# A change to a kernel

A Trainium2 kernel in Tile for eight cores. Each change is traced through the code before it is run; then its result is given, and at the end why.

## The inputs

From the reference program:

~~~python
D_MODEL = 1024
BATCH = 1
SEQ = 512
DEPTH = 2
DEC_BATCH = 1
DEC_SEQ = 256
PAST_LEN = 128
RMS_EPS = 1e-6
HEAD_DIM = 64
NEG_INF = -1e30
A_PATTERNS = ((128, 1), (512, 4), (2048, 16))
A_GROUPS = 3
A_HEADS_PER_GROUP = 4
A_HEADS = A_GROUPS * A_HEADS_PER_GROUP
A_BLOCK = 64
A_IN = 3 * A_HEADS * HEAD_DIM
A_OUT = A_HEADS_PER_GROUP * HEAD_DIM
T5_BUCKETS = 32
T5_MAX_DISTANCE = 1024
B_HEADS = 12
B_Q_RANK = 384
B_KV_RANK = 256
B_NOPE = 64
B_ROPE = 32
B_V = 64
B_IN = B_Q_RANK + B_KV_RANK + B_ROPE
B_OUT = B_HEADS * B_V
B_QBLOCK = 128
ROPE_THETA = 10000.0
EVEN_IN = A_IN + B_IN
EVEN_OUT = A_OUT + B_OUT
GRID_W = 64
C_HEADS = 16
C_WIN_ROWS = 8
C_WIN_COLS = 16
C_COL_BLOCK = 16
C_KEY_COLS = C_COL_BLOCK + C_WIN_COLS
C_IN = 3 * C_HEADS * HEAD_DIM
C_OUT = C_HEADS * HEAD_DIM
N_EXPERTS = 16
EXPERT_FF = 1024
CAPACITY_FACTOR = 2
N_EVEN = (DEPTH + 1) // 2
N_ODD = DEPTH // 2
kernel_name = "hybrid_dilated_mla_natten_ec_moe_encoder"
_drawn_inputs = setup_float32
def setup_float32(seed: int = 0) -> dict:
    key = jax.random.key(0)
    ks = jax.random.split(key, 24)
    def nrm(k, shape, scale):
        return jax.random.normal(k, shape, jnp.float32) * scale
    def gain(k, shape):
        return 1.0 + 0.02 * jax.random.normal(k, shape, jnp.float32)
    return {
        "x_prompt": jax.random.normal(ks[0], (BATCH, SEQ, D_MODEL), jnp.float32),
        "x_sample": jax.random.normal(ks[1], (DEC_BATCH, DEC_SEQ, D_MODEL), jnp.float32),
        "ln_mix_g": gain(ks[2], (DEPTH, D_MODEL)),
        "w_in_even": nrm(ks[3], (N_EVEN, D_MODEL, EVEN_IN), D_MODEL ** -0.5),
        "g_qa": gain(ks[4], (N_EVEN, B_Q_RANK)),
        "w_qb": nrm(ks[5], (N_EVEN, B_Q_RANK, B_HEADS * (B_NOPE + B_ROPE)), B_Q_RANK ** -0.5),
        "g_kva": gain(ks[6], (N_EVEN, B_KV_RANK)),
        "w_kvb": nrm(ks[7], (N_EVEN, B_KV_RANK, B_HEADS * (B_NOPE + B_V)), B_KV_RANK ** -0.5),
        "t5_table": nrm(ks[8], (T5_BUCKETS, A_HEADS), 0.2),
        "w_out_even": nrm(ks[9], (N_EVEN, EVEN_OUT, D_MODEL), EVEN_OUT ** -0.5),
        "w_in_odd": nrm(ks[10], (N_ODD, D_MODEL, C_IN), D_MODEL ** -0.5),
        "rpb": nrm(ks[11], (N_ODD, C_HEADS, 2 * C_WIN_ROWS - 1, 2 * C_WIN_COLS - 1), 0.2),
        "w_out_odd": nrm(ks[12], (N_ODD, C_OUT, D_MODEL), C_OUT ** -0.5),
        "ln_ffn_g": gain(ks[13], (DEPTH, D_MODEL)),
        "router": nrm(ks[14], (DEPTH, D_MODEL, N_EXPERTS), D_MODEL ** -0.5),
        "w_gate": nrm(ks[15], (DEPTH, N_EXPERTS, D_MODEL, EXPERT_FF), D_MODEL ** -0.5),
        "w_up": nrm(ks[16], (DEPTH, N_EXPERTS, D_MODEL, EXPERT_FF), D_MODEL ** -0.5),
        "w_down": nrm(ks[17], (DEPTH, N_EXPERTS, EXPERT_FF, D_MODEL), EXPERT_FF ** -0.5),
        "final_g": gain(ks[18], (D_MODEL,)),
    }
def setup_float32(seed=0):
    import zlib
    import numpy as np
    out = dict(_drawn_inputs(seed))
    spreads = {}
    factors = {'ln_mix_g': 3.587,
     'g_qa': 7.273,
     'g_kva': 5.216,
     't5_table': 2.775,
     'final_g': 8.403,
     'ln_ffn_g': 5.22}
    for name, (base, spread) in spreads.items():
        noise = np.random.default_rng([zlib.crc32(name.encode()), seed]).standard_normal(out[name].shape)
        drawn = base * np.exp(spread * noise) if base else spread * noise
        out[name] = __import__('jax').numpy.asarray(drawn.astype(out[name].dtype))
    for name, factor in factors.items():
        out[name] = (out[name] * factor).astype(out[name].dtype)
    return out
def setup_inputs():
    return {k: jnp.asarray(v).astype(jnp.bfloat16) for k, v in setup_float32(0).items()}
~~~

## The kernel

This version passes the check below. Parts that the changes do not touch are left out, as marked.

~~~python
import math
import numpy as np
import ml_dtypes
import concourse.bass as bass
from concourse import mybir
F32 = mybir.dt.float32
BF = mybir.dt.bfloat16
H16 = mybir.dt.float16
ACTF = mybir.ActivationFunctionType
ALU = mybir.AluOpType
AX = mybir.AxisListType
RG = [list(range(8))]
NEG = -8.0e30
EPS = 1e-6
BFN = ml_dtypes.bfloat16
def input_shard_spec():
    c = ("core_a", "core_b", "hbm")
    j = ("core_a", "core_b")
    return {
        "w_gate": (None, c, None, None),
        "w_up": (None, c, None, None),
        "w_down": (None, c, None, None),
        "w_qb": (None, None, j),
        "w_kvb": (None, None, j),
        "rpb": (None, c, None, None),
    }
def t5_bucket(rel):
    half = 16
    max_exact = 8
    n = np.abs(rel)
    large = max_exact + (
        np.log(np.maximum(n, 1) / max_exact) / np.log(1024 / max_exact) * (half - max_exact)
    ).astype(np.int32)
    large = np.minimum(large, half - 1)
    return (np.where(rel > 0, half, 0) + np.where(n < max_exact, n, large)).astype(np.int32)
def make_consts():
    C = {}
# ... lines 38 to 41 left out
    iota = np.tile(np.arange(64, dtype=np.float32)[None], (128, 1))
# ... lines 43 to 49 left out
    J = np.eye(128, dtype=np.float32)[::-1]
# ... lines 51 to 88 left out
        for vi in range(4):
# ... lines 90 to 103 left out
def kernel(tc, ins, outs):
    nc = tc.nc
    V, S, G = nc.vector, nc.scalar, nc.gpsimd
# ... lines 107 to 109 left out
        def matmul(*a, **k):
            i = nc.tensor.matmul(*a, **k)
            return tc.keep_in_program_order(i) if strict[0] else i
        @staticmethod
        def transpose(*a, **k):
            i = nc.tensor.transpose(*a, **k)
            return tc.keep_in_program_order(i) if strict[0] else i
    C = make_consts()
# ... lines 118 to 121 left out
    ctr = [0]
    def act(out, in_, func=ACTF.Copy, bias=0.0, scale=1.0, accum=None):
        kw = {}
        if accum is not None:
            kw["accum_out"] = accum
        return S.activation(out, in_, func, bias=bias, scale=scale, **kw)
    def flip(out, in_):
        ctr[0] ^= 1
        if ctr[0]:
            V.tensor_copy(out=out, in_=in_)
        else:
            act(out, in_)
    from contextlib import ExitStack
    ctx = ExitStack()
    with ctx:
        pool = lambda name, bufs=1, **kw: ctx.enter_context(tc.tile_pool(name=name, bufs=bufs, **kw))
        cp = pool("const")
        W = pool("wts", 2)
        L = pool("big", 2)
        sm = pool("small", 2)
        ps = pool("ps", 4, space=bass.MemoryType.PSUM)
        ps2 = pool("ps2", 2, space=bass.MemoryType.PSUM)
        dr = pool("dram", 1, space=bass.MemoryType.DRAM)
        def P1(shape, dt=F32, name="p1"):
            return ps.tile(shape, dt, name=name, tag="p1")
        cf = cp.tile([128, 193], F32, name="cf")
        cb = cp.tile([128, 544], BF, name="cb")
        ch = cp.tile([128, 704], H16, name="chh")
        xo = cp.tile([96, 1024], BF, name="xo")
        xp, xs = ins["x_prompt"], ins["x_sample"]
        ones = cp.tile([128, 1], BF, name="ones")
        V.memset(ones[:], 1.0)
        bulk = []
        def load(out, in_, lim=2, after=None):
            d = nc.sync.dma_start(out=out, in_=in_)
            deps = [after] if after is not None else []
            if len(bulk) >= lim:
                deps.append(bulk[-lim])
            for t in deps:
                tc.add_manual_dep(
                    d.ins, t.ins.name,
                    mybir.DependencyInfo(mybir.DependencyClass.Sync, mybir.DependencyReason.DATA), reason="bulk load pacing",
                )
            bulk.append(d)
            return d
# ... lines 167 to 174 left out
        ep = early.enter_context(tc.tile_pool(name="early", bufs=1))
        at = early.enter_context(tc.tile_pool(name="attn", bufs=2))
        eP = early.enter_context(tc.tile_pool(name="earlyP", bufs=1))
        phase = early.enter_context(ExitStack())
        eA = phase.enter_context(tc.tile_pool(name="earlyA", bufs=1))
        nc.scalar.dma_start(out=cb[:], in_=dcon["bf"][:, :])
        grow = cp.tile([64, 128], BF, name="grow")
# ... lines 182 to 191 left out
        identb, Jb, tri = cb[:, 0:128], cb[:, 128:256], cb[:, 256:384]
# ... lines 193 to 195 left out
        wB = eA.tile([128, 8, 672], BF, name="wB")
# ... lines 197 to 199 left out
        rk = eA.tile([96, 32], F32, name="rk")
        nc.scalar.dma_start(out=rk[:], in_=dcon["rk"][bass.ds(pid, 1)].rearrange("o p c -> (o p) c"))
        xl = eA.tile([128, 6, 1024], BF, name="xl")
# ... lines 203 to 212 left out
        wA = eP.tile([128, 8, 576], BF, name="wA")
# ... lines 214 to 219 left out
        def rstd_of(src, n, name, ssq_scale=1.0, cols=None):
            p = src.shape[0]
            junk = sm.tile([128, 1024], BF, name="junk_" + name, tag="jk")
            ssq = sm.tile([p, 1], F32, name="ssq_" + name, tag="ssq", bufs=4)
            act(junk[:p, : src.shape[1]], src, ACTF.Square, scale=ssq_scale, accum=ssq[:])
            return rstd_from(ssq, n, name)
        def rstd_from(ssq, n, name):
            sh = list(ssq.shape)
            t = sm.tile(sh, F32, name="ms_" + name, tag="ms%d" % sh[1], bufs=4)
            V.tensor_scalar(out=t[:], in0=ssq[:], scalar1=1.0 / n, scalar2=EPS, op0=ALU.mult, op1=ALU.add)
            r = sm.tile(sh, F32, name="rs_" + name, tag="rs%d" % sh[1], bufs=4)
            G.tensor_tensor(out=r[:], in0=t[:], in1=mhalf[: sh[0]].to_broadcast(sh) if sh[1] > 1 else mhalf[: sh[0]], op=ALU.pow)
            return r
        def gain_row(src):
            t = cp.tile([96, 1024], BF, name="gbc", tag="gbc", bufs=2)
            nc.sync.dma_start(out=t[:], in_=bass.AP(src.tensor, src.offset, [[0, 96], [1, 1024]]))
            return t
        wqb = eA.tile([128, 3, 288], BF, name="wqb")
        nc.sync.dma_start(out=wqb[:], in_=ins["w_qb"][0].rearrange("(k p) n -> p k n", p=128))
        wqx = ep.tile([128, 3, 3, 128], BF, name="wqx")
        wq4 = wqb[:].rearrange("p k (h d) -> p k h d", d=96)
        G.tensor_copy(out=wqx[:, :, :, 0:96], in_=wq4)
        G.tensor_copy(out=wqx[:, :, :, 96:112], in_=wq4[:, :, :, 80:96])
        G.tensor_copy(out=wqx[:, :, :, 112:128], in_=wq4[:, :, :, 64:80])
        wkvb = ep.tile([128, 2, 384], BF, name="wkvb")
# ... lines 245 to 248 left out
        rq = ep.tile([128, 384], F32, name="rq")
        nc.sync.dma_start(out=rq[64:128], in_=dcon["rq"][bass.ds(par, 1)].rearrange("o p c -> (o p) c"))
        t5c = eA.tile([33, 3], BF, name="t5c")
# ... lines 252 to 257 left out
        ohc = eA.tile([33, 2048], BF, name="ohc")
# ... lines 259 to 261 left out
        rtb = cp.tile([128, 2, 8, 16], BF, name="rtb")
# ... lines 263 to 266 left out
        gT = cp.tile([128, 64], F32, name="gT")
        gps = P1([128, 64], BF, name="gps")
        PE.transpose(gps[:], grow[:, :], identb[:64, :64])
        V.tensor_copy(out=gT[:], in_=gps[:])
        xoT = P1([128, 8, 96], BF, name="xoT")
        for k in range(8):
            PE.transpose(xoT[:, k], xo[:, k * 128 : (k + 1) * 128], identb[:96, :96])
        xof = eA.tile([128, 8, 96], F32, name="xof")
        V.tensor_tensor(out=xof[:], in0=xoT[:], in1=gT[:, 0:8].unsqueeze(2).to_broadcast([128, 8, 96]), op=ALU.mult)
        xoh = eA.tile([128, 8, 96], BF, name="xoh")
        xol = eA.tile([128, 8, 96], BF, name="xol")
        act(xoh[:], xof[:])
        G.tensor_tensor(out=xol[:], in0=xof[:], in1=xoh[:], op=ALU.subtract)
        r0 = rstd_of(xo[:], 1024, "x0")
        latp = ps2.tile([96, 1024], F32, name="latp", tag="p2")
        for c0, c1, o0 in ((0, 384, 0), (384, 672, 512)):
            for k in range(8):
                for hl, t in enumerate((xoh, xol)):
                    PE.matmul(
                        latp[:, o0 : o0 + c1 - c0], lhsT=t[:, k], rhs=wB[:, k, c0:c1],
                        start=(k == 0 and hl == 0), stop=(k == 7 and hl == 1),
                    )
        cq_ps, ckv_ps, kr_ps = latp[:, 0:384], latp[:, 512:768], latp[:, 768:800]
        rqn = rstd_of(cq_ps, 384, "cq", r0[:])
        rkn = rstd_of(ckv_ps, 256, "ckv", r0[:])
        rr = sm.tile([96, 2], F32, name="rr")
        V.tensor_tensor(out=rr[:, 0:1], in0=rqn[:], in1=r0[:], op=ALU.mult)
        V.tensor_tensor(out=rr[:, 1:2], in0=rkn[:], in1=r0[:], op=ALU.mult)
        latn = eA.tile([96, 768], F32, name="latn")
        act(latn[:, 0:384], cq_ps, scale=rr[:, 0:1])
        V.tensor_scalar(out=latn[:, 384:640], in0=ckv_ps, scalar1=rr[:, 1:2], scalar2=None, op0=ALU.mult)
        krn = sm.tile([96, 32], F32, name="krn")
        V.tensor_scalar(out=krn[:], in0=kr_ps, scalar1=r0[:], scalar2=None, op0=ALU.mult)
        V.memset(latn[:, 640:704], 0.0)
        V.memset(latn[:, 736:768], 0.0)
        ta = sm.tile([96, 16], F32, name="ta")
        tb = sm.tile([96, 16], F32, name="tb")
        G.tensor_tensor(out=ta[:], in0=krn[:, 0:16], in1=rk[:, 0:16], op=ALU.mult)
        G.tensor_tensor(out=tb[:], in0=krn[:, 16:32], in1=rk[:, 16:32], op=ALU.mult)
        G.tensor_tensor(out=latn[:, 704:720], in0=ta[:], in1=tb[:], op=ALU.subtract)
        G.tensor_tensor(out=ta[:], in0=krn[:, 16:32], in1=rk[:, 0:16], op=ALU.mult)
        G.tensor_tensor(out=tb[:], in0=krn[:, 0:16], in1=rk[:, 16:32], op=ALU.mult)
        G.tensor_tensor(out=latn[:, 720:736], in0=ta[:], in1=tb[:], op=ALU.add)
        xTh = L.tile([128, 8, 768], BF, name="xTh", tag="L")
        xTl = eP.tile([128, 8, 768], BF, name="xTl")
        for k in range(8):
            tp = P1([128, 768], BF, name="tp")
            for t in range(6):
                PE.transpose(tp[:, t * 128 : (t + 1) * 128], xl[:, t, k * 128 : (k + 1) * 128], identb)
            act(xTh[:, k], tp[:], scale=gT[:, k : k + 1])
            V.scalar_tensor_tensor(out=xTl[:, k], in0=tp[:], scalar=gT[:, k : k + 1], in1=xTh[:, k], op0=ALU.mult, op1=ALU.subtract)
        ssx = eP.tile([128, 6], F32, name="ssx")
        for t in range(6):
            jk = sm.tile([128, 1024], BF, name="jk", tag="jk")
            act(jk[:], xl[:, t], ACTF.Square, accum=ssx[:, t : t + 1])
        rsx = rstd_from(ssx, 1024, "xl")
        def projA(out, wsl, t0, n):
            for k in range(8):
                for hl, t in enumerate((xTh, xTl)):
                    PE.matmul(out, lhsT=wsl(k), rhs=t[:, k, t0 : t0 + n], start=(k == 0 and hl == 0), stop=(k == 7 and hl == 1))
        aqs = ep.tile([128, 3, 384], BF, name="aqs")
        akh = ep.tile([128, 4, 384], BF, name="akh")
        akl = ep.tile([128, 4, 384], BF, name="akl")
        def put_q(src, lo, g):
            me, ot = slice(lo, lo + 64), slice(64 - lo, 128 - lo)
            t = eP.tile([128, 384], F32, name="tqk", tag="tqk", bufs=2)
            V.tensor_tensor(out=t[me], in0=src, in1=rbc[me, 0:384], op=ALU.mult)
            act(aqs[me, g], t[me])
            V.tensor_tensor(out=aqs[ot, g], in0=t[me], in1=aqs[me, g], op=ALU.subtract)
        def put_k(src, lo, g, R):
            me, ot = slice(lo, lo + 64), slice(64 - lo, 128 - lo)
            t = eP.tile([128, 384], F32, name="tqk", tag="tqk", bufs=2)
            V.tensor_tensor(out=t[me], in0=src, in1=R[me], op=ALU.mult)
            act(akh[me, g], t[me])
            V.tensor_tensor(out=akl[me, g], in0=t[me], in1=akh[me, g], op=ALU.subtract)
            G.tensor_copy(out=akh[ot, g], in_=akh[me, g])
            G.tensor_copy(out=akl[ot, g], in_=akl[me, g])
        pA0 = P1([128, 384], name="pA")
        projA(pA0[:], lambda k: wA[:, k, 0:128], 0, 384)
        lsrc = eA.tile([128, 6, 2, 96], BF, name="lsrc")
        for h in range(2):
# ... lines 348 to 351 left out
            ltf = eA.tile([128, 3, 96], F32, name="ltf", bufs=1)
            n = 3 if h == 0 else 2
            V.tensor_tensor(
                out=ltf[:, 0:n], in0=lt[:, 0:n],
                in1=gT[:, 8 + 3 * h : 8 + 3 * h + n].unsqueeze(2).to_broadcast([128, n, 96]), op=ALU.mult,
            )
            if h == 1:
                V.tensor_copy(out=ltf[:, 2], in_=lt[:, 2])
            act(lsrc[:, 3 * h : 3 * h + 3, 0], ltf[:])
            V.tensor_tensor(out=lsrc[:, 3 * h : 3 * h + 3, 1], in0=ltf[:], in1=lsrc[:, 3 * h : 3 * h + 3, 0], op=ALU.subtract)
        lat = L.tile([128, 8, 6, 2, 96], BF, name="lat", tag="L")
        with tc.collective(replica_groups=RG, shared_outs=[lat[:]], sems=1) as cc:
            (rs,) = cc.sems
            cc.remote_dma_broadcast_einops(
                lat[:].rearrange("p r a b t -> p r (a b t)"), lsrc[:].rearrange("p a b t -> p (a b t)"),
                remote_sem=rs, repeat="R p f -> S p R f",
            )
            cc.wait_inc(rs, 16, acquire=[lat[:]])
        pA = P1([128, 384], name="pA")
        projA(pA[:], lambda k: wA[:, k, 128:256], 0, 384)
        rbc = eP.tile([128, 768], F32, name="rbc")
        rp = ps2.tile([128, 2, 512], F32, name="rp", tag="p2")
        for t in range(6):
            PE.matmul(rp[:, t // 3, t % 3 * 128 : t % 3 * 128 + 128], lhsT=rsx[:, t : t + 1].to_broadcast([128, 128]), rhs=identf, start=True, stop=True)
        for h in range(2):
            flip(rbc[:, h * 384 : (h + 1) * 384], rp[:, h, 0:384])
        R0 = rbc[:, 0:384]
        put_q(pA0[0:64], 0, 0)
# ... lines 380 to 389 left out
        vdr = dr.tile([1, 2048], BF, name="vdr")
        for vi, g in enumerate((0, 0, 1, 2)):
            vp = P1([1, 512], F32, name="vp")
            PE.matmul(vp[:], lhsT=t5c[:, g : g + 1], rhs=ohc[:, vi * 512 : (vi + 1) * 512], start=True, stop=True)
            vrow = eA.tile([1, 512], BF, name="vrow", bufs=2)
            V.tensor_copy(out=vrow[:], in_=vp[:])
            nc.gpsimd.dma_start(out=vdr[:, vi * 512 : (vi + 1) * 512], in_=vrow[:])
        mast = ep.tile([128, 4, 384], BF, name="mast")
        for vi in range(4):
            base = vdr[0:1, vi * 512 + 1 : vi * 512 + 2]
            hank = bass.AP(base.tensor, base.offset, [[1, 128], [1, 384]])
            nc.gpsimd.dma_start(out=mast[:, vi], in_=hank)
        rtf = cp.tile([128, 2, 8, 16], F32, name="rtf")
        G.tensor_tensor(
            out=rtf[:], in0=rtb[:],
            in1=gT[:, 13:29].rearrange("p (l k) -> p l k", l=2).unsqueeze(3).to_broadcast([128, 2, 8, 16]), op=ALU.mult,
        )
        def softmax(sp, u, w, scale):
            mx = sm.tile([128, 3], F32, name="mx", tag="mxa", bufs=4)
            V.tensor_reduce(out=mx[:, 0:u], in_=sp, axis=AX.X, op=ALU.max)
            nb = sm.tile([128, 3], F32, name="nb", tag="nba", bufs=4)
            V.tensor_scalar(out=nb[:, 0:u], in0=mx[:, 0:u], scalar1=-scale, scalar2=None, op0=ALU.mult)
            pf = at.tile([128, 1024], F32, name="pf", tag="pf")
            den = sm.tile([128, 3], F32, name="den", tag="dena", bufs=4)
            for i in range(u):
                act(pf[:, i * w : (i + 1) * w], sp[:, i], ACTF.Exp, bias=nb[:, i : i + 1], scale=scale, accum=den[:, i : i + 1])
            rd = sm.tile([128, 3], F32, name="rd", tag="rda", bufs=4)
            V.reciprocal(out=rd[:, 0:u], in_=den[:, 0:u])
            ph = at.tile([128, 1024], H16, name="ph", tag="ph")
            hw = u * w // 2
            for lo, hi in [(i * w, (i + 1) * w) for i in range(u)]:
                sc = rd[:, lo // w : lo // w + 1]
                if lo < hw:
                    V.tensor_scalar(out=ph[:, lo : min(hi, hw)], in0=pf[:, lo : min(hi, hw)], scalar1=sc, scalar2=None, op0=ALU.mult)
                if hi > hw:
                    m = max(lo, hw)
                    G.tensor_scalar(out=ph[:, m:hi], in0=pf[:, m:hi], scalar1=sc, scalar2=1.0, op0=ALU.mult, op1=ALU.mult)
            return ph, u, w
        def transp(ph, u, w):
            pt = P1([128, 1024], H16, name="pt")
            for c in range(u * w // 128):
                PE.transpose(pt[:, c * 128 : (c + 1) * 128], ph[:, c * 128 : (c + 1) * 128], ch[:, 0:128])
            pts = at.tile([128, 1024], H16, name="pts", tag="pts")
            hw = u * w // 2
            act(pts[:, 0:hw], pt[:, 0:hw])
            V.tensor_copy(out=pts[:, hw : 2 * hw], in_=pt[:, hw : 2 * hw])
            return pts
        osrc = ep.tile([128, 2, 8, 2, 48], BF, name="osrc")
        def put_o(op, n, outs_):
            lo = at.tile([64, 384], F32, name="olo", tag="olo", bufs=1)
            of = at.tile([64, 384], F32, name="of", tag="of", bufs=1)
            oh = at.tile([64, 384], BF, name="oh", tag="oh", bufs=1)
            act(lo[:, 0:n], op[64:128])
            V.tensor_tensor(out=of[:, 0:n], in0=op[0:64], in1=lo[:, 0:n], op=ALU.add)
            act(oh[:, 0:n], of[:, 0:n])
            for cs, dst, view in outs_:
                G.tensor_copy(out=dst(0), in_=view(oh[:, cs]))
                V.tensor_tensor(out=dst(1), in0=view(of[:, cs]), in1=view(oh[:, cs]), op=ALU.subtract)
        def scores_a(b):
            sp = ps2.tile([128, 1024], F32, name="sp", tag="p2")
            nk = 256 if b < 2 else 128
            m0 = (128, 0, 128)[b]
            k0 = 0 if b < 2 else 256
            q0 = b * 128
            for vi, (qg, kg) in enumerate(((0, 0), (0, 3), (1, 1), (2, 2))):
                o = sp[:, vi * nk : (vi + 1) * nk]
                PE.matmul(o, lhsT=Jb, rhs=mast[:, vi, m0 : m0 + nk], start=True, stop=False)
                PE.matmul(o, lhsT=aqs[:, qg, q0 : q0 + 128], rhs=akh[:, kg, k0 : k0 + nk], start=False, stop=False)
                PE.matmul(o, lhsT=aqs[:, qg, q0 : q0 + 128], rhs=akl[:, kg, k0 : k0 + nk], start=False, stop=True)
            return softmax(sp[:, 0 : 4 * nk].unsqueeze(1), 1, 4 * nk, 0.125)
        def pv_a(b, pts):
            nt = 2 if b < 2 else 1
            tl = [0, 1] if b < 2 else [2]
            op = P1([128, 128], name="op")
            for c in range(4 * nt):
                vi, x_ = divmod(c, nt)
                t = tl[x_]
                v_ = (vA[:, t, 0], vA[:, t + 3, 0], vA[:, t, 1], vA[:, t, 2])[vi]
                PE.matmul(op[:], lhsT=v_.rearrange("p l d -> p (l d)"), rhs=pts[:, c * 128 : (c + 1) * 128], start=(c == 0), stop=(c == 4 * nt - 1))
            put_o(op[:], 128, [(
                slice(0, 128), lambda hl, b=b: osrc[0:64, 1, :, hl, 16 * b : 16 * b + 16].rearrange("p r (g i) -> p g r i", i=8),
                lambda o: o.rearrange("p (g r i) -> p g r i", g=2, r=8),
            )])
        vA = ep.tile([128, 6, 3, 2, 64], H16, name="vA")
        def v_a(t):
            n = 192 if t < 3 else 64
            pv = P1([128, 192], name="pv")
            for k in range(8):
                for hl, x_ in enumerate((xTh, xTl)):
                    PE.matmul(pv[:, 0:n], lhsT=x_[:, k, t * 128 : (t + 1) * 128], rhs=wA[:, k, 384 : 384 + n], start=(k == 0 and hl == 0), stop=(k == 7 and hl == 1))
            ng = n // 64
            pvg = pv[:, 0:n].rearrange("p (g d) -> p g d", d=64)
            act(vA[:, t, 0:ng, 0], pvg, scale=rsx[:, t : t + 1])
            V.scalar_tensor_tensor(out=vA[:, t, 0:ng, 1], in0=pvg, scalar=rsx[:, t : t + 1], in1=vA[:, t, 0:ng, 0], op0=ALU.mult, op1=ALU.subtract)
        phase.close()
        eB = early.enter_context(tc.tile_pool(name="earlyB", bufs=1, reuse_waits="tile"))
        latq = eB.tile([128, 6, 384], BF, name="latq")
        for (t0, n, o0) in ((0, 32, 0), (64, 16, 256)):
# ... lines 488 to 491 left out
        latk = eB.tile([128, 4, 768], BF, name="latk")
# ... lines 493 to 495 left out
        qB = eB.tile([96, 3, 384], F32, name="qB")
        kB = eB.tile([96, 3, 768], F32, name="kB")
        vB = eB.tile([128, 6, 3, 2, 64], H16, name="vB")
        for h in range(3):
# ... lines 500 to 503 left out
            t1 = at.tile([96, 384], F32, name="t1", bufs=1)
            t2 = at.tile([96, 384], F32, name="t2", bufs=1)
# ... lines 506 to 508 left out
        for o0, n, tsl in ((512, 256, slice(64, 96)), (0, 512, slice(0, 64))):
# ... lines 510 to 523 left out
        wo0 = W.tile([128, 8, 1024], BF, name="wo0", tag="w")
# ... lines 525 to 533 left out
        def load_expert(layer, e, which, after=None):
            nload[0] += 1
            wp = W if nload[0] in (1, 6, 7, 12, 13) else W2
            t = wp.tile([128, 8, 1024], BF, name="w_%s%d%d" % (which, layer, e), tag="w")
            src = ins["w_" + which][layer, e].rearrange("(k p) f -> p k f", p=128)
            for q in range(4):
                load(out=t[:, 2 * q : 2 * q + 2], in_=src[:, 2 * q : 2 * q + 2], after=after if q < 2 else None)
            wt[(layer, e, which)] = t
# ... lines 542 to 544 left out
        def scores_b(u):
            sp = ps2.tile([128, 1024], F32, name="spb", tag="p2")
            if u == 0:
                for h in range(3):
                    PE.matmul(sp[:, h * 256 : (h + 1) * 256], lhsT=qB[:, h, 256:384], rhs=kB[:, h, 512:768], start=True, stop=True)
                return softmax(sp[:, 0:768].rearrange("p (u w) -> p u w", w=256), 3, 256, scB)
            for b in range(2):
                PE.matmul(sp[:, b * 512 : (b + 1) * 512], lhsT=qB[:, u - 1, b * 128 : b * 128 + 128], rhs=kB[:, u - 1, 0:512], start=True, stop=True)
            return softmax(sp[:].rearrange("p (u w) -> p u w", w=512), 2, 512, scB)
        def pv_b(u, pts):
            op = P1([128, 384], name="op")
            ov = []
            if u == 0:
                for h in range(3):
                    for c in range(2):
                        cc_ = 2 * h + c
                        PE.matmul(op[:, h * 128 : (h + 1) * 128], lhsT=vB[:, 4 + c, h].rearrange("p l d -> p (l d)"), rhs=pts[:, cc_ * 128 : (cc_ + 1) * 128], start=(c == 0), stop=(c == 1))
                    hp, c_ = hrow(h)
                    ov.append((slice(h * 128, (h + 1) * 128), lambda hl, hp=hp, c_=c_: osrc[hp, c_, :, hl, 32:48], lambda o: o.rearrange("p (r i) -> p r i", r=8)))
                put_o(op[:], 384, ov)
                return
            h = u - 1
            for b in range(2):
                for c in range(4):
                    cc_ = 4 * b + c
                    PE.matmul(op[:, b * 128 : (b + 1) * 128], lhsT=vB[:, c, h].rearrange("p l d -> p (l d)"), rhs=pts[:, cc_ * 128 : (cc_ + 1) * 128], start=(c == 0), stop=(c == 3))
            hp, c_ = hrow(h)
            put_o(op[:, 0:256], 256, [(slice(0, 256), lambda hl: osrc[hp, c_, :, hl, 0:32], lambda o: o.rearrange("p (r i) -> p r i", r=8))])
# ... lines 573 to 589 left out
        ph3 = scores_b(3)
        pt2 = transp(*ph2)
        v_a(3)
        pv_b(2, pt2)
        oall = eB.tile([128, 2, 8, 2, 48], BF, name="oall")
        with tc.collective(replica_groups=RG, shared_outs=[oall[:]], sems=2) as cc:
            for c in range(2):
                if c == 1:
# ... lines 598 to 602 left out
                    pv_b(3, pt3)
                    ta0 = transp(*pa0)
                    pa2 = scores_a(2)
                    pv_a(0, ta0)
                    ta1 = transp(*pa1)
                    pv_a(1, ta1)
                    pv_a(2, transp(*pa2))
                cc.remote_dma_broadcast_einops(
                    oall[:, c].rearrange("p r c t -> p r (c t)"), osrc[:, c].rearrange("p r c t -> p r (c t)"),
                    remote_sem=cc.sems[c], rearrange="R p S f -> S p R f",
                )
            for c in range(2):
                cc.wait_inc(cc.sems[c], 16, acquire=[oall[:, c]])
        strict[0] = False
        oT = eB.tile([128, 2, 4, 2, 96], BF, name="oT")
        for c in range(2):
            oav = oall[:, c].rearrange("p (j s) l t -> p s j l t", s=2)
            oTv = oT[:, c].rearrange("p j l (t s) -> p s j l t", s=2)
            V.tensor_copy(out=oTv[:, 0], in_=oav[:, 0])
            act(oTv[:, 1], oav[:, 1])
        xr = cp.tile([96, 1024], F32, name="xr")
        pos_ = [P1([96, 512], name="po") for _ in range(2)]
        for c in range(2):
            for n in range(2):
                for j in range(4):
                    for hl in range(2):
                        PE.matmul(
                            pos_[n][:], lhsT=oT[:, c, j, hl], rhs=wo0[:, 2 * j + c, n * 512 : (n + 1) * 512],
                            start=(c == 0 and j == 0 and hl == 0), stop=(c == 1 and j == 3 and hl == 1),
                        )
        for n in range(2):
            V.tensor_tensor(out=xr[:, n * 512 : (n + 1) * 512], in0=xo[:, n * 512 : (n + 1) * 512], in1=pos_[n][:], op=ALU.add)
# ... lines 635 to 637 left out
        wC = lp.tile([128, 8, 3, 128], BF, name="wC")
        rb = lp.tile([2, 512], BF, name="rb")
        rb8 = lp.tile([2, 512], BF, name="rb8")
        rdr = dr.tile([2, 512], BF, name="rdr")
        mp = lp.tile([128, 2, 8, 48], BF, name="mp")
        msm = lp.tile([128, 2, 2, 4, 64], BF, name="msm")
        bmp = lp.tile([128, 3, 2, 8, 32], BF, name="bmp")
        bms = lp.tile([128, 2, 2, 4, 64], BF, name="bms")
# ... lines 646 to 668 left out
        def rstd_x(name):
            ss = sm.tile([96, 2], F32, name="ss_" + name, tag="ssx2", bufs=2)
            for n in range(2):
                junk = sm.tile([128, 1024], BF, name="junk_" + name, tag="jk")
                act(junk[:96, 0:512], xr[:, n * 512 : (n + 1) * 512], ACTF.Square, scale=1.0 / 32, accum=ss[:, n : n + 1])
            t = sm.tile([96, 1], F32, name="ms_" + name, tag="ms1", bufs=4)
            V.scalar_tensor_tensor(out=t[:], in0=ss[:, 0:1], scalar=EPS, in1=ss[:, 1:2], op0=ALU.add, op1=ALU.add)
            r = sm.tile([96, 1], F32, name="rs_" + name, tag="rs1", bufs=4)
            G.tensor_tensor(out=r[:], in0=t[:], in1=mhalf[:96], op=ALU.pow)
            return r
        def moe(layer):
            with tc.tile_pool(name="moe%d" % layer, bufs=1, reuse_waits="tile") as mo:
                moe_(layer, mo)
        def moe_(layer, mo):
            gb = gbs[layer]
            rs_x = rstd_x("f%d" % layer)
            hT = mo.tile([128, 8, 96], F32, name="hT", tag="hT")
# ... lines 686 to 694 left out
            mx = sm.tile([96, 1], F32, name="rmx", tag="mx", bufs=4)
            V.tensor_reduce(out=mx[:], in_=lg[:], axis=AX.X, op=ALU.max, negate=True)
            nb = sm.tile([96, 1], F32, name="rnb", tag="nb", bufs=4)
            V.tensor_tensor(out=nb[:], in0=mx[:], in1=rs_x[:], op=ALU.mult)
            aff = sm.tile([96, 16], F32, name="aff")
            den = sm.tile([96, 1], F32, name="rden", tag="den", bufs=4)
            act(aff[:], lg[:], ACTF.Exp, bias=nb[:], scale=rs_x[:], accum=den[:])
            rd = sm.tile([96, 1], F32, name="rrd", tag="rd", bufs=4)
            V.reciprocal(out=rd[:], in_=den[:])
            V.tensor_scalar(out=aff[:], in0=aff[:], scalar1=rd[:], scalar2=None, op0=ALU.mult)
            affa = sm.tile([128, 6, 16], F32, name="affa")
            with tc.collective(replica_groups=RG, shared_outs=[affa[:]], sems=1) as cc:
                (rs,) = cc.sems
                cc.remote_dma_broadcast_einops(affa[:], aff[:], remote_sem=rs, repeat="R (g p) f -> S (R p) g f", sizes=dict(g=6, p=16))
                cc.wait_inc(rs, 16, acquire=[affa[:]])
            h16 = mo.tile([96, 1024], H16, name="h16", tag="h16")
            pin(V.scalar_tensor_tensor(out=h16[:], in0=xr[:], scalar=rs_x[:], in1=gb[:], op0=ALU.mult, op1=ALU.mult))
            hall = L.tile([128, 6, 1024], H16, name="hall", tag="L")
            with tc.collective(replica_groups=RG, shared_outs=[hall[:]], sems=1) as cc:
                (rs,) = cc.sems
                cc.remote_dma_broadcast_einops(hall[:], h16[:], remote_sem=rs, repeat="R (g p) f -> S (R p) g f", sizes=dict(g=6, p=16))
                cc.wait_inc(rs, 16, acquire=[hall[:]])
            am = sm.tile([128, 2, 6], F32, name="am")
            amc = V.tensor_copy(out=am[:].rearrange("p e g -> p g e"), in_=affa[:, :, bass.ds(pid * 2, 2)])
# ... lines 719 to 729 left out
            OHp = mo.tile([128, 4, 2, 64], H16, name="OHp", tag="OHp")
            OHs = mo.tile([128, 2, 2, 32], H16, name="OHs", tag="OHs")
            bps = []
            for e in range(2):
                bp = ps2.tile([128, 1024], F32, name="bp", tag="p2")
# ... lines 735 to 737 left out
            for e in range(2):
                B = mo.tile([128, 768], F32, name="Bm", tag="Bm", bufs=2)
# ... lines 740 to 742 left out
                for g in range(6):
                    lo, hi = (0, 512) if g < 4 else (512, 768)
                    M = mo.tile([128, hi - lo], BF, name="Mm", tag="Mm%d" % g, bufs=1)
# ... lines 746 to 759 left out
                rk_ = sm.tile([128, 6], F32, name="rk_")
# ... lines 761 to 769 left out
            xe = mo.tile([128, 8, 2, 96], H16, name="xe", tag="xe")
# ... lines 771 to 780 left out
            OGp = mo.tile([128, 4, 2, 64], H16, name="OGp", tag="OGp")
            OGs = mo.tile([128, 2, 2, 32], H16, name="OGs", tag="OGs")
# ... lines 783 to 787 left out
            OTP = mo.tile([128, 4, 128], H16, name="OTP", tag="OTP")
            OTS = mo.tile([64, 2, 128], H16, name="OTS", tag="OTS")
            yep = mo.tile([128, 1024], H16, name="yep", tag="yep")
            yes = mo.tile([64, 1024], H16, name="yes", tag="yes")
            def scatter_mats():
                tpp = P1([128, 6, 128], H16, name="tpo")
                for g in range(4):
                    PE.transpose(tpp[:, g], OGp[:, g].rearrange("p e m -> p (e m)"), ch[:, 0:128])
                for g in range(2):
                    PE.transpose(tpp[0:64, 4 + g], OGs[:, g].rearrange("p e m -> p (e m)"), ch[:, 0:128])
                V.tensor_copy(out=OTP[:], in_=tpp[:, 0:4])
                act(OTS[:], tpp[0:64, 4:6])
            for e in range(2):
                wg, wu, wd = wt[(layer, e, "gate")], wt[(layer, e, "up")], wt[(layer, e, "down")]
                hid = mo.tile([128, 8, 96], H16, name="hid", tag="hid", bufs=2)
                for fh in range(2):
# ... lines 804 to 810 left out
                    th = mo.tile([128, 4, 96], F32, name="th")
                    act(th[:], gp[:], ACTF.Tanh, scale=0.5)
                    tg = mo.tile([128, 4, 96], F32, name="tg")
# ... lines 814 to 823 left out
            if layer == 0:
                nload[0] += 1
                wo1 = (W if nload[0] in (1, 6, 7, 12, 13) else W2).tile([128, 8, 1024], BF, name="wo1", tag="w")
# ... lines 827 to 831 left out
            ysrc = L.tile([128, 2, 6, 512], H16, name="ysrc", tag="L")
            yall = L.tile([128, 2, 6, 512], H16, name="yall", tag="L")
# ... lines 834 to 841 left out
            with tc.collective(replica_groups=RG, shared_outs=[yall[:]], sems=2) as cc:
                for n in range(2):
                    cc.remote_dma_broadcast_einops(yall[:, n], ysrc[:, n], remote_sem=cc.sems[n], rearrange="R (S p) g f -> S (R p) g f", sizes=dict(p=16))
                for n in range(2):
                    cc.wait_inc(cc.sems[n], 16, acquire=[yall[:, n]])
            for n in range(2):
                sp_ = P1([96, 512], name="sump")
# ... lines 849 to 854 left out
        mc = cst.enter_context(tc.tile_pool(name="mixc", bufs=1, reuse_waits="tile"))
        wo1 = wt["wo1"]
        qblk = mc.tile([128, 2, 4, 128], H16, name="qblk")
        qsm = mc.tile([128, 2, 256], H16, name="qsm")
# ... lines 859 to 862 left out
        dgr = mc.tile([96, 96], F32, name="dgr")
        V.tensor_scalar(out=dgr[:], in0=identf[:96, :96], scalar1=rc[:], scalar2=None, op0=ALU.mult)
        hsrc = mc.tile([128, 2, 4, 96], H16, name="hsrc")
# ... lines 866 to 873 left out
        hA = L.tile([128, 2, 8, 384], H16, name="hA", tag="L")
        with tc.collective(replica_groups=RG, shared_outs=[hA[:]], sems=2) as cc:
# ... lines 876 to 879 left out
            for kh in range(2):
                cc.wait_inc(cc.sems[kh], 16, acquire=[hA[:, kh]])
        pcs = [P1([128, 4, 96], name="pc") for _ in range(4)]
        pc2 = ps2.tile([128, 2, 512], F32, name="pc2", tag="p2")
# ... lines 884 to 895 left out
        nat = mc.tile([128, 2, 768], H16, name="nat")
# ... lines 897 to 908 left out
        KST = (0, 8, 24, 32)
        vwin = mc.tile([128, 4, 256], H16, name="vwin")
# ... lines 911 to 913 left out
        ocs = mc.tile([128, 8, 96], H16, name="ocs")
        vC = mc.tile([128, 10, 128], H16, name="vC")
        def vC_tiles(i0, i1):
            pvt = P1([128, 4, 128], H16, name="pvt")
            for i in range(i0, i1):
                src = vwin[:, i // 2, (i % 2) * 128 : (i % 2) * 128 + 128] if i < 8 else nat[:, 1, 512 + (i - 8) * 128 : 640 + (i - 8) * 128]
                PE.transpose(pvt[:, i - i0], src, ch[:, 0:128])
            flip(vC[:, i0:i1], pvt[:, 0 : i1 - i0])
        for pr in range(3):
            sp = ps2.tile([128, 4, 256], F32, name="spc", tag="p2")
# ... lines 924 to 937 left out
            mx = sm.tile([128, 4], F32, name="mxc", tag="mxc", bufs=3)
            V.tensor_reduce(out=mx[:], in_=sp[:], axis=AX.X, op=ALU.max)
            nb = sm.tile([128, 4], F32, name="nbc", tag="nbc", bufs=3)
            V.tensor_scalar(out=nb[:], in0=mx[:], scalar1=-0.125, scalar2=None, op0=ALU.mult)
            den = sm.tile([128, 4], F32, name="denc", tag="denc", bufs=3)
            pf = mc.tile([128, 4, 256], H16, name="pfc", tag="pf", bufs=2)
            for u in range(4):
                act(pf[:, u], sp[:, u], ACTF.Exp, bias=nb[:, u : u + 1], scale=0.125, accum=den[:, u : u + 1])
            rd = sm.tile([128, 4], F32, name="rdc", tag="rdc", bufs=3)
            V.reciprocal(out=rd[:], in_=den[:])
            dg = mc.tile([128, 4, 128], H16, name="dgc", tag="dg", bufs=2)
            for u in range(4):
                V.tensor_scalar(out=dg[:, u], in0=ch[:, 0:128], scalar1=rd[:, u : u + 1], scalar2=None, op0=ALU.mult)
            pts = mc.tile([128, 8, 128], H16, name="ptsc", tag="pts", bufs=2)
# ... lines 952 to 970 left out
        oca = mc.tile([128, 8, 96], H16, name="oca")
        with tc.collective(replica_groups=RG, shared_outs=[oca[:]], sems=1) as cc:
            (rs,) = cc.sems
            cc.remote_dma_broadcast_einops(oca[:], ocs[:], remote_sem=rs, rearrange="R p S f -> S p R f")
            cc.wait_inc(rs, 16, acquire=[oca[:]])
        for n in range(2):
            po = P1([96, 512], name="po")
# ... lines 978 to 983 left out
        yo = lp.tile([96, 1024], BF, name="yo")
# ... lines 985 to 989 left out
        ya = L.tile([128, 2, 6, 512], BF, name="ya", tag="L")
        with tc.collective(replica_groups=RG, shared_outs=[ya[:]], sems=2) as cc:
            for n in range(2):
                cc.remote_dma_broadcast_einops(ya[:, n], yo[:, n * 512 : (n + 1) * 512], remote_sem=cc.sems[n], repeat="R (g p) f -> S (R p) g f", sizes=dict(g=6, p=16))
            for n in range(2):
                cc.wait_inc(cc.sems[n], 16, acquire=[ya[:, n]])
        for n in range(2):
            ns = slice(n * 512, (n + 1) * 512)
# ... lines 998 to 1000 left out
~~~

## The check

Each version is built for the chip and then run in the instruction-level simulator with its race detector on. The run must end, and the outputs must be finite and agree with the reference within bounds. A version can fail by a data race, a semaphore race, a deadlock, NaN or inf, wrong values, a read of memory that it has not written, or a refusal by the build. The simulator fills memory that was never written with NaN and refuses most reads of bytes that still belong to an earlier tile. Tile gives a tile its slot at its first write; tiles of one tag take their slots in the order in which the code first writes them, while other ready work may be reordered; a deadlock over slots is found when the kernel is built.

## Change 1, to the kernel above

~~~diff
--- before.py
+++ after.py
@@ -279,13 +279,28 @@
         G.tensor_tensor(out=xol[:], in0=xof[:], in1=xoh[:], op=ALU.subtract)
         r0 = rstd_of(xo[:], 1024, "x0")
         latp = ps2.tile([96, 1024], F32, name="latp", tag="p2")
-        for c0, c1, o0 in ((0, 384, 0), (384, 672, 512)):
-            for k in range(8):
-                for hl, t in enumerate((xoh, xol)):
-                    PE.matmul(
-                        latp[:, o0 : o0 + c1 - c0], lhsT=t[:, k], rhs=wB[:, k, c0:c1],
-                        start=(k == 0 and hl == 0), stop=(k == 7 and hl == 1),
-                    )
+        def lat_mm():
+            for c0, c1, o0 in ((0, 384, 0), (384, 672, 512)):
+                for k in range(8):
+                    for hl, t in enumerate((xoh, xol)):
+                        PE.matmul(
+                            latp[:, o0 : o0 + c1 - c0], lhsT=t[:, k], rhs=wB[:, k, c0:c1],
+                            start=(k == 0 and hl == 0), stop=(k == 7 and hl == 1),
+                        )
+                        yield
+        lmm = lat_mm()
+        for _ in range(18):
+            next(lmm)
+        xTh = L.tile([128, 8, 768], BF, name="xTh", tag="L")
+        xTl = eP.tile([128, 8, 768], BF, name="xTl")
+        for k in range(8):
+            tp = P1([128, 768], BF, name="tp")
+            for t in range(6):
+                PE.transpose(tp[:, t * 128 : (t + 1) * 128], xl[:, t, k * 128 : (k + 1) * 128], identb)
+            for _ in range(2):
+                next(lmm, None)
+            act(xTh[:, k], tp[:], scale=gT[:, k : k + 1])
+            V.scalar_tensor_tensor(out=xTl[:, k], in0=tp[:], scalar=gT[:, k : k + 1], in1=xTh[:, k], op0=ALU.mult, op1=ALU.subtract)
         cq_ps, ckv_ps, kr_ps = latp[:, 0:384], latp[:, 512:768], latp[:, 768:800]
         rqn = rstd_of(cq_ps, 384, "cq", r0[:])
         rkn = rstd_of(ckv_ps, 256, "ckv", r0[:])
@@ -307,18 +322,13 @@
         G.tensor_tensor(out=ta[:], in0=krn[:, 16:32], in1=rk[:, 0:16], op=ALU.mult)
         G.tensor_tensor(out=tb[:], in0=krn[:, 0:16], in1=rk[:, 16:32], op=ALU.mult)
         G.tensor_tensor(out=latn[:, 720:736], in0=ta[:], in1=tb[:], op=ALU.add)
-        xTh = L.tile([128, 8, 768], BF, name="xTh", tag="L")
-        xTl = eP.tile([128, 8, 768], BF, name="xTl")
-        for k in range(8):
-            tp = P1([128, 768], BF, name="tp")
-            for t in range(6):
-                PE.transpose(tp[:, t * 128 : (t + 1) * 128], xl[:, t, k * 128 : (k + 1) * 128], identb)
-            act(xTh[:, k], tp[:], scale=gT[:, k : k + 1])
-            V.scalar_tensor_tensor(out=xTl[:, k], in0=tp[:], scalar=gT[:, k : k + 1], in1=xTh[:, k], op0=ALU.mult, op1=ALU.subtract)
         ssx = eP.tile([128, 6], F32, name="ssx")
         for t in range(6):
             jk = sm.tile([128, 1024], BF, name="jk", tag="jk")
-            act(jk[:], xl[:, t], ACTF.Square, accum=ssx[:, t : t + 1])
+            if t % 2:
+                V.scalar_tensor_tensor(out=jk[:], in0=xl[:, t], scalar=1.0, in1=xl[:, t], op0=ALU.mult, op1=ALU.mult, accum_out=ssx[:, t : t + 1])
+            else:
+                act(jk[:], xl[:, t], ACTF.Square, accum=ssx[:, t : t + 1])
         rsx = rstd_from(ssx, 1024, "xl")
         def projA(out, wsl, t0, n):
             for k in range(8):
@@ -357,7 +367,7 @@
             )
             if h == 1:
                 V.tensor_copy(out=ltf[:, 2], in_=lt[:, 2])
-            act(lsrc[:, 3 * h : 3 * h + 3, 0], ltf[:])
+            V.tensor_copy(out=lsrc[:, 3 * h : 3 * h + 3, 0], in_=ltf[:])
             V.tensor_tensor(out=lsrc[:, 3 * h : 3 * h + 3, 1], in0=ltf[:], in1=lsrc[:, 3 * h : 3 * h + 3, 0], op=ALU.subtract)
         lat = L.tile([128, 8, 6, 2, 96], BF, name="lat", tag="L")
         with tc.collective(replica_groups=RG, shared_outs=[lat[:]], sems=1) as cc:
@@ -375,6 +385,18 @@
             PE.matmul(rp[:, t // 3, t % 3 * 128 : t % 3 * 128 + 128], lhsT=rsx[:, t : t + 1].to_broadcast([128, 128]), rhs=identf, start=True, stop=True)
         for h in range(2):
             flip(rbc[:, h * 384 : (h + 1) * 384], rp[:, h, 0:384])
+        vdr = dr.tile([1, 2048], BF, name="vdr")
+        vrow = eA.tile([1, 2048], BF, name="vrow")
+        for vi, g in enumerate((0, 0, 1, 2)):
+            vp = P1([1, 512], F32, name="vp")
+            PE.matmul(vp[:], lhsT=t5c[:, g : g + 1], rhs=ohc[:, vi * 512 : (vi + 1) * 512], start=True, stop=True)
+            flip(vrow[:, vi * 512 : (vi + 1) * 512], vp[:])
+        nc.gpsimd.dma_start(out=vdr[:, :], in_=vrow[:])
+        mast = ep.tile([128, 4, 384], BF, name="mast")
+        for vi in range(4):
+            base = vdr[0:1, vi * 512 + 1 : vi * 512 + 2]
+            hank = bass.AP(base.tensor, base.offset, [[1, 128], [1, 384]])
+            nc.gpsimd.dma_start(out=mast[:, vi], in_=hank)
         R0 = rbc[:, 0:384]
         put_q(pA0[0:64], 0, 0)
         put_q(pA0[64:128], 64, 1)
@@ -387,23 +409,6 @@
         pA = P1([64, 384], name="pA")
         projA(pA[:], lambda k: wA[:, k, 192:256], 384, 384)
         put_k(pA[:], 0, 3, rbc[:, 384:768])
-        vdr = dr.tile([1, 2048], BF, name="vdr")
-        for vi, g in enumerate((0, 0, 1, 2)):
-            vp = P1([1, 512], F32, name="vp")
-            PE.matmul(vp[:], lhsT=t5c[:, g : g + 1], rhs=ohc[:, vi * 512 : (vi + 1) * 512], start=True, stop=True)
-            vrow = eA.tile([1, 512], BF, name="vrow", bufs=2)
-            V.tensor_copy(out=vrow[:], in_=vp[:])
-            nc.gpsimd.dma_start(out=vdr[:, vi * 512 : (vi + 1) * 512], in_=vrow[:])
-        mast = ep.tile([128, 4, 384], BF, name="mast")
-        for vi in range(4):
-            base = vdr[0:1, vi * 512 + 1 : vi * 512 + 2]
-            hank = bass.AP(base.tensor, base.offset, [[1, 128], [1, 384]])
-            nc.gpsimd.dma_start(out=mast[:, vi], in_=hank)
-        rtf = cp.tile([128, 2, 8, 16], F32, name="rtf")
-        G.tensor_tensor(
-            out=rtf[:], in0=rtb[:],
-            in1=gT[:, 13:29].rearrange("p (l k) -> p l k", l=2).unsqueeze(3).to_broadcast([128, 2, 8, 16]), op=ALU.mult,
-        )
         def softmax(sp, u, w, scale):
             mx = sm.tile([128, 3], F32, name="mx", tag="mxa", bufs=4)
             V.tensor_reduce(out=mx[:, 0:u], in_=sp, axis=AX.X, op=ALU.max)
@@ -470,6 +475,11 @@
                 slice(0, 128), lambda hl, b=b: osrc[0:64, 1, :, hl, 16 * b : 16 * b + 16].rearrange("p r (g i) -> p g r i", i=8),
                 lambda o: o.rearrange("p (g r i) -> p g r i", g=2, r=8),
             )])
+        rtf = cp.tile([128, 2, 8, 16], F32, name="rtf")
+        G.tensor_tensor(
+            out=rtf[:], in0=rtb[:],
+            in1=gT[:, 13:29].rearrange("p (l k) -> p l k", l=2).unsqueeze(3).to_broadcast([128, 2, 8, 16]), op=ALU.mult,
+        )
         vA = ep.tile([128, 6, 3, 2, 64], H16, name="vA")
         def v_a(t):
             n = 192 if t < 3 else 64
@@ -591,6 +601,20 @@
         pt2 = transp(*ph2)
         v_a(3)
         pv_b(2, pt2)
+        xr = cp.tile([96, 1024], F32, name="xr")
+        oT = eB.tile([128, 2, 4, 2, 96], BF, name="oT")
+        def o_relayout(c):
+            oav = oall[:, c].rearrange("p (j s) l t -> p s j l t", s=2)
+            oTv = oT[:, c].rearrange("p j l (t s) -> p s j l t", s=2)
+            V.tensor_copy(out=oTv[:, 0], in_=oav[:, 0])
+            act(oTv[:, 1], oav[:, 1])
+        def out_proj(c, n):
+            for j in range(4):
+                for hl in range(2):
+                    PE.matmul(
+                        po[:, n], lhsT=oT[:, c, j, hl], rhs=wo0[:, 2 * j + c, n * 512 : (n + 1) * 512],
+                        start=(c == 0 and j == 0 and hl == 0), stop=(c == 1 and j == 3 and hl == 1),
+                    )
         oall = eB.tile([128, 2, 8, 2, 48], BF, name="oall")
         with tc.collective(replica_groups=RG, shared_outs=[oall[:]], sems=2) as cc:
             for c in range(2):
@@ -604,34 +628,26 @@
                     ta0 = transp(*pa0)
                     pa2 = scores_a(2)
                     pv_a(0, ta0)
+                    cc.wait_inc(cc.sems[0], 16, acquire=[oall[:, 0]])
+                    o_relayout(0)
+                    po = ps2.tile([96, 2, 512], F32, name="po", tag="p2")
                     ta1 = transp(*pa1)
+                    out_proj(0, 0)
                     pv_a(1, ta1)
-                    pv_a(2, transp(*pa2))
+                    ta2 = transp(*pa2)
+                    out_proj(0, 1)
+                    pv_a(2, ta2)
                 cc.remote_dma_broadcast_einops(
                     oall[:, c].rearrange("p r c t -> p r (c t)"), osrc[:, c].rearrange("p r c t -> p r (c t)"),
                     remote_sem=cc.sems[c], rearrange="R p S f -> S p R f",
                 )
-            for c in range(2):
-                cc.wait_inc(cc.sems[c], 16, acquire=[oall[:, c]])
+            cc.wait_inc(cc.sems[1], 16, acquire=[oall[:, 1]])
+        o_relayout(1)
+        for n in range(2):
+            out_proj(1, n)
         strict[0] = False
-        oT = eB.tile([128, 2, 4, 2, 96], BF, name="oT")
-        for c in range(2):
-            oav = oall[:, c].rearrange("p (j s) l t -> p s j l t", s=2)
-            oTv = oT[:, c].rearrange("p j l (t s) -> p s j l t", s=2)
-            V.tensor_copy(out=oTv[:, 0], in_=oav[:, 0])
-            act(oTv[:, 1], oav[:, 1])
-        xr = cp.tile([96, 1024], F32, name="xr")
-        pos_ = [P1([96, 512], name="po") for _ in range(2)]
-        for c in range(2):
-            for n in range(2):
-                for j in range(4):
-                    for hl in range(2):
-                        PE.matmul(
-                            pos_[n][:], lhsT=oT[:, c, j, hl], rhs=wo0[:, 2 * j + c, n * 512 : (n + 1) * 512],
-                            start=(c == 0 and j == 0 and hl == 0), stop=(c == 1 and j == 3 and hl == 1),
-                        )
         for n in range(2):
-            V.tensor_tensor(out=xr[:, n * 512 : (n + 1) * 512], in0=xo[:, n * 512 : (n + 1) * 512], in1=pos_[n][:], op=ALU.add)
+            V.tensor_tensor(out=xr[:, n * 512 : (n + 1) * 512], in0=xo[:, n * 512 : (n + 1) * 512], in1=po[:, n], op=ALU.add)
         early.close()
         lp = pool("late")
         W2 = pool("wts2", 4, reuse_waits="tile")
~~~

### Trace

**Step 1. Hunks in order.**
- `lat_mm` turns the `latp` matmuls (p2 tag, two banks) into a generator. `xTh` (tag L), `xTl` and the `tp` tiles (tag p1) move up.
- Odd `t` of the `ssx` loop goes to VectorE with `accum_out`.
- The high half of `lsrc` is now copied by VectorE.
- `vdr`, `vrow`, `vp` and `mast` move before `put_q`. `vrow` grows to [1, 2048].
- `rtf` moves down.
- `xr` and `oT` are created earlier. `o_relayout` and `out_proj` are defined.
- `cc.sems[0]` is waited on inside the `c == 1` branch. `po` (p2) replaces two p1 tiles.
- `o_relayout(1)` and `out_proj(1, n)` follow the collective, before `strict[0] = False`.

**Step 2. Does the generator issue every matmul?** It holds 2 × 8 × 2 = 32 matmuls, one before each `yield`. `for _ in range(18): next(lmm)` issues 18: all 16 of columns 0:384, then `k=0`, `hl=0` and `hl=1` of columns 384:672. Trip k=0 of the transpose loop issues two more, trip 3 brings the total to 26, and trip 6 reaches 32. Trip 7 calls `next(lmm, None)` on a finished generator, and the default absorbs the end. `rqn` is traced afterwards, so both groups are complete in the text. The generator's `k` and `t` are its own locals, so the outer loop does not disturb them.

**Step 3. Can the interleaved transposes spoil the open group?** The second group writes `latp[:, 512:800]`, the tile's second 2 KiB bank. The transposes write `tp`, 1536 bytes in a p1 bank. The Trainium skill's PSUM page confines a `first_mm` clear to the bank of its output, and a 2-byte transpose likewise clears only its own bank. Group one ended before group two opened in its separate bank. The partial sum survives.

**Step 4. Slots around the moved transposes.** `tp` is released by `act(xTh[:, k]...)` and the VectorE operation into `xTl`, and neither reads `latp`. No p1 tile stands between the old and new places, so p1 order is unchanged. Tag L still sees `xTh`, then `lat`. No cycle arises.

**Step 5. Sum of squares on VectorE.** Trips t=0, 2, 4 use ScalarE and t=1, 3, 5 use VectorE. Each writes its own column of `ssx`, an F32 tile. Both inputs are the same `xl[:, t]`, so they start in one quadrant, and no PSUM operand is involved. `(x * 1.0) * x` is the square, computed in fp32. The Trainium skill describes accumulator outputs for VectorE but does not say which reduction `scalar_tensor_tensor` applies. Addition is what `rstd_from(ssx, 1024, "xl")` needs. This remains a small uncertainty. `jk` has two slots, each freed after one instruction.

**Step 6. `lsrc`.** The F32 to BF copy moves to VectorE, and the subtraction still reads the rounded high part afterwards. The low part compensates whichever engine rounds. This closes.

**Step 7. Bias vector.** Trips vi=0..3 write `vrow[:, 0:512]` through `vrow[:, 1536:2048]` by `flip`, then one DMA writes all 2048 elements of `vdr`. The `mast` read for vi=3 starts at 1537 and ends at 1537 + 127 + 383 = 2047, in bounds. `vdr` is a tracked DRAM tile, so the reads follow its write. `t5c` and `ohc` are created well before.

Could p1 starve? `pA0` and the second `pA` are still unread, holding two of four slots. The `vp` tiles use the other two and are freed by `flip`, which does not depend on `put_q`. Slots come from a free pool, so the older two need not be released first.

**Step 8. Space.** `eA` grows from 2 × 1024 to 4096 bytes for `vrow`: 2048 bytes per partition. Printed tiles of the early phase, padded to 32 bytes: const 15616, W 32768, L 36864, `ep` 24576, `at` 23296, `eP` 27680, `eA` 45792. That is 206592. The small pool's printed tags, early and late together, come to about 7.9 KiB, giving roughly 214.4 KB against about 212,800. The version before would stand at about 212.4 KB, a few hundred bytes under, without any tile of the left-out lines. Several left-out blocks may allocate small tiles, and whether late small tags are charged at this point is not printed. The total therefore cannot be formed firmly; a refusal for space stays open as the main doubt.

**Step 9. `rtf`.** Only function definitions and unrelated work lie between its old and new places. Its inputs `rtb` and `gT` exist. No printed line between reads it.

**Step 10. The early wait.** The `c = 0` pass sends `osrc[:, 0]` on `cc.sems[0]`. Only in the `c = 1` pass does `cc.wait_inc(cc.sems[0], 16, acquire=[oall[:, 0]])` occur. Every core sends its first part before waiting for its peers' first parts, so no cross-core circle forms. Each semaphore still gets one wait of 16, and `sems[1]` keeps its own. The second transfer lands in `oall[:, 1]`, while `o_relayout(0)` reads only `oall[:, 0]`. Neither a data race nor a shared increment appears.

**Step 11. Slot of `po`.** Tag p2 has two slots. Before `po` come the scores of `pa0`, `pa1` and `pa2`, each freed once its exponentials are done. `po` is first written by `out_proj(0, 0)`, after `transp(*pa1)`, and no score depends on `po`. No further p2 tile is needed until `po` is read into `xr`. No slot cycle.

**Step 12. Long accumulation in `po`.** `[96, 2, 512]` F32 puts n=0 and n=1 in separate banks. For n=0, `start` is true at c=0, j=0, hl=0. Seven more matmuls follow, then `pv_a(1)`, `transp(*pa2)` and `pv_a(2)` write p1 banks, then eight matmuls at c=1 accumulate, the last with `stop`. Each n gets 16 terms, as before. `strict[0]` stays set until the last `out_proj(1, n)`, so `start` leads in order. `wo0` is created earlier; its left-out loads are not shown in full.

Does the closure find `po`? It is bound in the branch before the first call and rebound only in the final phase.

**Step 13. Readers.** `oT[:, 1]` is filled by `o_relayout(1)` before `out_proj(1, n)`. `xr` takes `xo` from SBUF and `po[:, n]` as the only PSUM input. `early.close()` follows all of these.

**Step 14. Weighing.** No certain fault was found in values, ordering or slots. The riskiest new access is `o_relayout(0)` reading `oall` inside the open collective, closed by the `wait_inc` on `cc.sems[0]` with `acquire=[oall[:, 0]]`. The remaining danger is the 2 KiB of `vrow`, a possible refusal for space, followed by the accumulator's reduction. The forecast is a pass.

Verdict before the run: it passes the check (chance of passing: 70 in 100).

### Result

The version was refused by the build.

~~~text
ValueError: Not enough space for pool "earlyA" with 44.71875 kb per partition, max_allocated=0 in MemoryType.SB. There was 43.125 kb per partition left
Pool allocated at kernel.py:208
~~~

## Trying a fix

Step 8 left this open. `earlyA` asks 44.71875 kb where 43.125 kb is left, 1632 bytes too much; the change's `vrow = eA.tile([1, 2048], BF, name="vrow")` added 2048. Halving the row restores the old size and keeps paired transfers and the early position.

~~~diff
--- before.py
+++ after.py
@@ -387,10 +387,12 @@
             flip(rbc[:, h * 384 : (h + 1) * 384], rp[:, h, 0:384])
         vdr = dr.tile([1, 2048], BF, name="vdr")
-        vrow = eA.tile([1, 2048], BF, name="vrow")
         for vi, g in enumerate((0, 0, 1, 2)):
+            if vi % 2 == 0:
+                vrow = eA.tile([1, 1024], BF, name="vrow")
             vp = P1([1, 512], F32, name="vp")
             PE.matmul(vp[:], lhsT=t5c[:, g : g + 1], rhs=ohc[:, vi * 512 : (vi + 1) * 512], start=True, stop=True)
-            flip(vrow[:, vi * 512 : (vi + 1) * 512], vp[:])
-        nc.gpsimd.dma_start(out=vdr[:, :], in_=vrow[:])
+            flip(vrow[:, vi % 2 * 512 : (vi % 2 + 1) * 512], vp[:])
+            if vi % 2 == 1:
+                nc.gpsimd.dma_start(out=vdr[:, (vi - 1) * 512 : (vi + 1) * 512], in_=vrow[:])
         mast = ep.tile([128, 4, 384], BF, name="mast")
         for vi in range(4):
~~~

The pool falls by 2048 bytes to 42.71875 kb, 416 bytes under the limit. One slot makes the third row part wait for the first DMA, which depends on nothing later, so no cycle forms. Both DMAs together still fill all of `vdr`. The refusal may have hidden another fault: the reduction behind `accum_out`, or the wait and reads inside the open collective. These weigh more than the space, yet a pass is likelier. Chance of passing: 77 in 100.

The patched version passed the check.

The run confirms that the pool fits and that the values meet the bounds; the patched version was not run on a chip. The patch cures the fault. It gives up the single DMA into `vdr`, and the third `flip` now waits for the first DMA. "Keeps paired transfers" is false: the change had one transfer, and the pairs are new. The run proves no hunk alone.

## Why change 1 failed

The rule comes from the build's message: a pool must fit in what the pools already open leave per partition. The printed `eA` tiles sum to exactly the 45792 bytes of the message when the one-partition `vrow` is counted with its full row of 4096 bytes, so such a tile reserves its row on every partition. Before the change `vrow` was `eA.tile([1, 512], BF, name="vrow", bufs=2)`, half as large, so the pool needed 43744 bytes and fitted. Nothing else in the change enlarges `eA`.

On a chip. The build refuses this version, so no program exists and nothing reaches a chip.

The trace in hindsight. Step 8 went wrong in its conclusion. It had `eA` right at 45792 and the growth at 2048, then wrote that the total "cannot be formed firmly".

Its printed tiles came to 206592 without the small pool. The printed `sm` tags recount to 7872 bytes, about 7.7 KiB rather than 7.9, giving 214464 against about 212,800. Tiles in unseen lines could only add to that.

Its doubt was whether late `sm` tags count early. `sm = pool("small", 2)` is opened once for the whole kernel, so its slots for all tags are reserved throughout. The late tags are 2048 bytes and do decide the case on the printed tiles. The message agrees: of about 212,800 bytes, about 168,700 were taken before `earlyA`, and the printed tiles of the other pools come to 168672 with the late tags charged. Without them about 2,000 bytes would have to come from unseen lines.

The version before the change gave a second bound, which step 8 had nearly formed: its printed tiles leave about 400 bytes free, and these cannot absorb 2048.

Step 2 calls the generator finished at trip 7. It is still suspended at its last `yield`, and the first `next(lmm, None)` of that trip ends it, with the same result. The waiting that step 10 speaks of is done by this core's later accesses to `oall[:, 0]`; `cc.wait_inc` itself executes nothing. The `accum_out` line that step 5 doubted stands unchanged in the patched version, which met the bounds.

To carry over. When a change merges small rotating tiles into one larger tile, add up every pool open at that point, including all tags of long-lived pools, and compare the growth with the room the earlier version had. A one-partition tile costs its full row on every partition.
